# A change to a kernel

A Trainium2 kernel in raw Bass. Each change is traced through the code before it is run; then its result is given, and at the end why.

## The inputs

From the reference program:

~~~python
D_MODEL = 1024
BATCH = 1
SEQ = 512
DEPTH = 1
CHUNK = 64
Q_BLOCK = 128
N_MEM = 256
EPS = 1e-6
SB_HD = 128
SB_HEADS = D_MODEL // SB_HD
SB_W = SB_HEADS * SB_HD
ML_HEADS = 4
ML_HD = D_MODEL // ML_HEADS
ML_W = ML_HEADS * ML_HD
X_HEADS = 4
X_HD = D_MODEL // X_HEADS
X_W = X_HEADS * X_HD
CONV_W = 4
D_FF = 4 * D_MODEL
N_BRANCH = 3
IN_SIZES = (SB_W, SB_W, SB_W, ML_W, ML_W, ML_W, ML_W, ML_HEADS, ML_HEADS, X_W, N_BRANCH * D_MODEL)
IN_SPLITS = tuple(int(v) for v in np.cumsum(IN_SIZES)[:-1])
N_IN = int(sum(IN_SIZES))
GRID_W = 64
CTX_LEN = 256
N_BRANCH_2 = 4
MIX_WIDTH = D_MODEL // N_BRANCH_2
POOL_WINDOWS = (2, 4, 8, 16)
POOL_GROUPS = len(POOL_WINDOWS)
FNET_GROUPS = 4
HYENA_ORDER = 2
HYENA_BANDS = 16
HYENA_POS_DIM = 1 + 2 * HYENA_BANDS
HYENA_FILTER_HIDDEN = 64
HYENA_DECAY_TARGET = 1e-2
HYENA_FAST_DECAY = 0.3
HYENA_SLOW_DECAY = 1.5
HYENA_DECAY_SHIFT = 0.05
SHORT_CONV = 3
NA_HEAD_DIM = 64
NA_HEADS = MIX_WIDTH // NA_HEAD_DIM
NA_WIN_H = 8
def setup_inputs(seed=0):
    out = dict(first_inputs(seed))
    for name, value in second_inputs(seed + 1).items():
        if name != "x":
            out[name + "_2"] = value
    return out
def setup_inputs(seed=0):
    import zlib
    import numpy as np
    out = dict(_drawn_inputs(seed))
    spreads = {}
    factors = {'g_mix': 4.226,
     'b_gate': 8.0,
     'conv_b': 64.0,
     'ml_norm_g': 8.0,
     'g_mem': 8.0,
     'q_norm_g': 8.0,
     'k_norm_g': 8.0,
     'g_mlp': 3.335,
     'ctx_2': 6.533,
     'c_ctx_2': 3.08,
     'b_mod_2': 8.0,
     'norm1_g_2': 8.0,
     'norm2_g_2': 40.668,
     'pool_scale_2': 59.437,
     'hyena_conv_b_2': 29.659,
     'hyena_filt_w1_2': 6.187,
     'hyena_filt_b1_2': 8.0,
     'hyena_filt_w2_2': 5.972,
     'hyena_filt_b2_2': 8.0,
     'hyena_filt_w3_2': 5.218,
     'hyena_filt_b3_2': 39.774,
     'hyena_freq_2': 8.0,
     'na_rpb_2': 200.0,
     'ffn_conv_b_2': 200.0,
     'final_norm_g_2': 25.722}
    for name, (base, spread) in spreads.items():
        noise = np.random.default_rng([zlib.crc32(name.encode()), seed]).standard_normal(out[name].shape)
        drawn = base * np.exp(spread * noise) if base else spread * noise
        out[name] = jnp.asarray(drawn.astype(out[name].dtype))
    for name, factor in factors.items():
        out[name] = (out[name] * factor).astype(out[name].dtype)
    return out
~~~

## The kernel

This version passes the check below. Parts that the changes do not touch are left out, as marked.

~~~python
from contextlib import ExitStack
import numpy as np
import concourse.bass as bass
from concourse import mybir
F32 = mybir.dt.float32
F32R = mybir.dt.float32r
ALU = mybir.AluOpType
ACT = mybir.ActivationFunctionType
AX = mybir.AxisListType.X
P = 128
D = 1024
KT = D // P
S = 512
TT = S // P
M = 256
MT = M // P
EPS = 1e-6
# ... lines 18 to 21 left out
MIX = 256
GATES2 = 4
NA_HEADS, NA_HD = 4, 64
GRID = 64
# ... lines 26 to 37 left out
COL_AT, NCOLS = {}, 0
for _name, _n in COLS:
    COL_AT[_name] = NCOLS
# ... lines 41 to 72 left out
        self.prog, self.n, self.chunks = prog, n, chunks
        self.bodies, self.per, self.base, self.marks, self.heads = {}, {}, {}, {}, {}
class Engine:
    def __init__(self, prog, sem):
        self.prog, self.steps, self.counter = prog, [], Counter(sem)
# ... lines 78 to 115 left out
        self.loop, self.marks, self.chunk = None, {}, 0
# ... lines 117 to 124 left out
    def mark(self, name, event):
        (self.loop.marks if self.loop else self.marks)[name] = event
        return event
    def last(self, name):
        if self.loop is None:
            return Last(self.marks.get(name))
        if name in self.loop.marks:
            return Last(self.loop.marks[name])
        return Last(self.marks.get(name), pending=self.loop, name=name)
# ... lines 134 to 140 left out
        self.chunk = first + chunks * n
# ... lines 142 to 161 left out
class Machine:
    def __init__(self, nc, total_chunks, stream):
        self.nc, self.prog, self.total, self.stream, self.loaded = nc, Program(), total_chunks, stream, 0
        sem = nc.alloc_semaphore
        self.pe, self.act, self.dve = (Engine(self.prog, sem(n)) for n in ("pe_done", "act_done", "dve_done"))
        self.pool, self.sp = (Engine(self.prog, sem(n)) for n in ("pool_done", "sp_done"))
        self.raw_in = [Counter(sem(f"raw_in{s}"), 16) for s in range(SLOTS)]
        self.hi_split, self.lo_split, self.used = (Counter(sem(n)) for n in ("hi_split", "lo_split", "chunk_used"))
        self.base = -(-nc.sbuf_base // 32) * 32 if isinstance(nc.sbuf_base, int) else 16896
        at = self.place
# ... lines 172 to 174 left out
        self.bank = [nc.alloc_psum_tensor(f"bank{b}", [P, 512], F32) for b in range(8)]
    def place(self, name, kib, shape, dtype=F32):
        return self.nc.alloc_sbuf_tensor_at(name, shape, dtype, offset=self.base + int(kib * 1024))
# ... lines 178 to 185 left out
    def take(self, matmuls, *waits, later=None):
        c, slot = self.prog.chunk, self.prog.chunk % SLOTS
        self.prog.chunk += 1
        if self.prog.loop or c + LEAD < self.total:
            if later is None:
                self.split_high(c + LEAD)
            else:
                later.append(lambda: self.split_high(c + LEAD))
        return self.pe.do(lambda e, j: matmuls(e, j, self.whi[slot], self.wlo[slot]),
                          self.chunk_event(self.lo_split, c), *waits, counter=self.used)
# ... lines 196 to 231 left out
    def fetch(self, name, dst, src, *waits):
        self.load_chunks(self.prog.chunk + SLOTS)
        return self.sp.do(lambda e, j: e.dma_start(dst, src), *waits, counter=Counter(self.nc.alloc_semaphore(name), 16))
    def bank_free(self, b):
        return self.prog.last(f"bank{b} free")
    def free_bank(self, b, event):
        self.prog.mark(f"bank{b} free", event)
    def product_tile(self, b, hi, lo, *waits, cols=S, later=None):
        def mm(e, j, whi, wlo):
            out = self.bank[b][:, 0:cols]
            for k in range(KT):
                w = slice(k * P, (k + 1) * P)
                e.matmul(out, whi[:, w], hi[:, k, 0:cols], start=(k == 0), stop=False)
                e.matmul(out, whi[:, w], lo[:, k, 0:cols], start=False, stop=False)
                i = e.matmul(out, wlo[:, w], hi[:, k, 0:cols], start=False, stop=(k == KT - 1))
            return i
        return self.take(mm, self.bank_free(b), *waits, later=later)
    def product_rows(self, banks, hi, lo, k0, nk, width, total_k, *waits):
        def mm(e, j, whi, wlo):
            for t, b in enumerate(banks):
                tok = slice(t * P, (t + 1) * P)
                out = self.bank[b][:, 0:width]
                for n in range(nk):
                    k, w = k0 + n, slice(n * width, (n + 1) * width)
                    e.matmul(out, hi[:, k, tok], whi[:, w], start=(k == 0), stop=False)
                    e.matmul(out, lo[:, k, tok], whi[:, w], start=False, stop=False)
                    i = e.matmul(out, hi[:, k, tok], wlo[:, w], start=False, stop=(k == total_k - 1))
            return i
        if k0 == 0:
            waits = (*waits, *(self.bank_free(b) for b in banks))
        return self.take(mm, *waits)
    def split(self, hi, lo, src, *waits):
        a = self.act.do(lambda e, j: e.activation(hi(j), src(j), ACT.Copy), *waits)
        return self.dve.do(lambda e, j: e.tensor_tensor(lo(j), src(j), hi(j).bitcast(F32), ALU.subtract), a)
def program(nc, t):
    plan = stream_plan()
    m = Machine(nc, len(plan), t["stream"])
    pe, act, dve, pool, sp = m.pe, m.act, m.dve, m.pool, m.sp
    prog, last, mark, place, bank = m.prog, m.prog.last, m.prog.mark, m.place, m.bank
    consts = place("consts", 48, [P, len(CONSTS), P])
    cols = place("cols", 53.5, [P, NCOLS])
    small = place("small", 55, [P, 256])
    C = {n: consts[:, i, :] for i, n in enumerate(CONSTS)}
    ident, ones = C["ident"], C["ones"]
    epsc = small[:, 255:256]
    def col(name, i=0):
        return cols[:, COL_AT[name] + i:COL_AT[name] + i + 1]
    hhi, hlo = place("hhi", 56, [P, KT, S], F32R), place("hlo", 72, [P, KT, S], F32R)
# ... lines 280 to 283 left out
    mod = place("mod", 206.625, [P, 48, 2])
# ... lines 285 to 329 left out
    def run_all(steps):
        for step in steps:
            step()
        steps.clear()
    def raw_tile(b, dst, *waits, on_act=None):
        w = m.product_tile(b, hhi, hlo, h_ready, later=on_act)
        store = lambda: m.free_bank(b, act.do(lambda e, j: e.activation(dst(j), bank[b][:], ACT.Copy), w, *waits))
# ... lines 337 to 340 left out
    def dve_now():
        return Event(dve.counter, dve.counter.n)
    def act_now():
        return Event(act.counter, act.counter.n)
    def pe_now():
        return Event(pe.counter, pe.counter.n)
    def used_now():
        return Event(m.used, m.used.n)
    sq = [place(f"sqa{i}", 120 + 2 * i, [P, S]) for i in range(2)]
    norm(x0, S, hhi, hlo, lambda k: col("g_mix", k), None, sq, place("ra", 124, [P, S]), got_x)
    h_ready = dve_now()
# ... lines 352 to 359 left out
    def tiles_to(dst, scale, hi, lo, base=0, cols_=S, count=SLOTS):
# ... lines 361 to 367 left out
        for k0 in range(0, KT, nk):
            w = m.product_rows(list(range(toks)), hi, lo, k0, nk, width, KT, h_ready)
        for tt in range(toks):
# ... lines 371 to 377 left out
    CUT = [0, 512, 896, 1152, 1280]
# ... lines 379 to 392 left out
        on_act, on_dve = [], []
# ... lines 394 to 504 left out
    for tt in range(TT):
# ... lines 506 to 541 left out
    def ml_head():
# ... lines 543 to 547 left out
            def scores(e, j, c=c):
                for k in range(2):
                    i = e.matmul(bank[4 + c][:, 0:S - P * c], kst2[:, k, c * P:(c + 1) * P], mq[:, j * 2 + k, c * P:S],
                                 start=(k == 0), stop=(k == 1))
                return i
            sc = pe.do(scores, ks, m.bank_free(4 + c))
        mark("ml kst read", sc)
        on_act, on_dve = [], []
# ... lines 556 to 559 left out
        for c in range(TT):
            a = act.do(lambda e, j, c=c: e.activation(wgt[:, diag(c)], dg[:, c, :], ACT.Exp, bias=small[:, bass.ds(j + c * 4, 1)]),
                       d, ac, last("wgt read"))
            if c < TT - 1:
                a = act.do(lambda e, j, c=c: e.activation(wgt[:, CUT[c] + P:CUT[c + 1]], bank[3][:, (c + 1) * P:S], ACT.Exp,
                                                          bias=small[:, bass.ds(j + c * 4, 1)]))
# ... lines 566 to 573 left out
        for i in range(TT):
            def sums(e, j, i=i):
                for c in range(i + 1):
                    at = CUT[c] + (i - c) * P
# ... lines 578 to 587 left out
            a2 = act.do(lambda e, j, i=i: e.activation(hst[:, i, :], hm[:, j, i, :], ACT.Square, accum_out=small[:, bass.ds(j + (32 + i * 4), 1)]), a, last("hst read"))
# ... lines 589 to 599 left out
    def ml_out():
# ... lines 601 to 603 left out
        for c in range(2):
            def turn(e, j, c=c):
# ... lines 606 to 608 left out
            tr = pe.do(turn, x, m.bank_free(4 + c))
# ... lines 610 to 634 left out
    def mem_tiles(dst, hi, lo, ready, scale=None):
# ... lines 636 to 641 left out
        for k0 in range(0, KT, 2):
            w = m.product_rows([0, 1], memhi, memlo, k0, 2, 512, KT, mem_ready)
        for tt in range(MT):
# ... lines 645 to 685 left out
    def x_head():
        qs = dve.do(lambda e, j: e.tensor_copy(xqst[:], xq[:, bass.ds(j * 2, 2), :]), rq_set, last("xqst read"))
        vs = dve.do(lambda e, j: e.tensor_copy(xvst[:], xv[:, :, bass.ds(j * X_HD, X_HD)]), last("xvst read"))
        for tt in range(TT):
# ... lines 690 to 696 left out
        on_act, on_dve = [], []
# ... lines 698 to 701 left out
        for tt in range(TT):
            a = act.do(lambda e, j, tt=tt: e.activation(xp[:, tt, :], bank[4 + tt][:, 0:M], ACT.Exp, bias=nb[:, tt:tt + 1],
                                                        scale=small[:, bass.ds(j * 4 + (68 + tt), 1)], accum_out=rsum[:, tt:tt + 1]), x, last("xp read"))
# ... lines 705 to 709 left out
        for tt in range(TT):
            x2 = dve.do(lambda e, j, tt=tt: e.tensor_scalar(xp[:, tt, :], xp[:, tt, :], rinv[:, tt:tt + 1], None, ALU.mult), x)
        for mt in range(MT):
            def turn(e, j, mt=mt):
# ... lines 714 to 716 left out
            tr = pe.do(turn, x2, m.bank_free(4 + mt))
# ... lines 718 to 723 left out
            def out(e, j, c=c):
                for mt in range(MT):
                    i = e.matmul(bank[6 + c][:], xvst[:, mt, c * P:(c + 1) * P], xpt[:, mt, :], start=(mt == 0), stop=(mt == MT - 1))
                return i
# ... lines 728 to 737 left out
    def split_all(hi, lo, src, n, *waits):
        def body():
            m.split(lambda j: hi[:, j, :], lambda j: lo[:, j, :], lambda j: src[:, j, :], *waits)
# ... lines 741 to 744 left out
    def add_tiles(hi, lo, ready, *waits):
# ... lines 746 to 754 left out
    h_ready = dve_now()
# ... lines 756 to 768 left out
    def down(hi, lo, nk, ready, finish):
        for n in range(nk // 2):
            def mm(e, j, whi, wlo, n=n):
# ... lines 772 to 781 left out
    for half in range(2):
# ... lines 783 to 785 left out
        prog.loop_of(2, HALF // 2, lambda: down(uhi, ulo, HALF, u_ready, lambda o, w: dve.do(
            lambda e, j: e.tensor_tensor(resid[:, j * 4 + o, :], bank[o][:], resid[:, j * 4 + o, :], ALU.add), w)))
    ff_done = used_now()
    gsc = small[:, 100:148]
    x = dve_now()
    for w in range(2):
        x = dve.do(lambda e, j, w=w: e.tensor_tensor(mod[:, :, w], mod[:, :, w], cols[:, COL_AT["b_mod"]:COL_AT["b_mod"] + 48], ALU.add), x)
    SH1, SC1, G1, SH2, SC2, G2 = range(0, 48, 8)
# ... lines 794 to 812 stand in the diff
        f = cols[0:64, COL_AT["freq"]:COL_AT["freq"] + 1]
        x = dve.do(lambda e, j: e.tensor_scalar(fa[:], ps, bias, f, ALU.add, ALU.mult), *waits)
        x = dve.do(lambda e, j: e.tensor_scalar(fb[:], fa[:], 1.0 / TWO_PI, ROUND, ALU.mult, ALU.add), x)
        x = dve.do(lambda e, j: e.tensor_scalar(fb[:], fb[:], -ROUND, None, ALU.add), x)
        for part in TWO_PI_PARTS:
# ... lines 818 to 863 stand in the diff
                for f in range(2):
                    for k in range(TT):
                        w = slice((f * TT + k) * P, (f * TT + k + 1) * P)
                        e.matmul(bank[2 * n + f][:], whi[:, w], hi[:, k, :], start=(k == 0), stop=False)
                        e.matmul(bank[2 * n + f][:], whi[:, w], lo[:, k, :], start=False, stop=False)
                        i = e.matmul(bank[2 * n + f][:], wlo[:, w], hi[:, k, :], start=False, stop=(k == TT - 1))
                return i
# ... lines 871 to 926 stand in the diff
        def twice(dst, a_, w, x):
            return dve.do(lambda e, j: e.tensor_tensor(dst[:, 2 * w - 1:pn], a_[:, 2 * w - 1:pn], a_[:, w - 1:pn - w], ALU.add), x)
        if i == 0:
            x = twice(s2t, pin, 1, x)
            x4 = twice(s4t, s2t, 2, x)
            lo_, lo_off, hi_, hi_off = s2t, 0, s4t, 1
        else:
            x = twice(s2t, pin, 1, x)
            x = twice(s4t, s2t, 2, x)
            x = twice(s2t, s4t, 4, x)
            x4 = twice(s4t, s2t, 8, x)
            lo_, lo_off, hi_, hi_off = s2t, 3, s4t, 7
# ... lines 939 to 952 stand in the diff
            y = pe.do(lambda e, j, tt=tt, i=i: e.matmul(bank[4 + tt][:, i * 256:(i + 1) * 256], pj[:, FNET + i, tt * P:(tt + 1) * P], cs64[:],
# ... lines 954 to 960 stand in the diff
                    w = slice(kk * 512, (kk + 1) * 512)
                    vhi, vlo = parts(2 * n + kk, i)
                    e.matmul(bank[i][:], vhi, whi[:, w], start=(s == 0 and n == 0 and kk == 0), stop=False)
# ... lines 964 to 970 stand in the diff
            return vh[:, k, w], vl[:, k, w]
        return part
    for s in range(2):
        for n in range(2):
            w = position_chunk(s, n, fourier_part(s), v_ready)
    for i in range(2):
# ... lines 977 to 996 stand in the diff
    zh, zl = place("hy_zh", 154, [P, TT, MIX], F32R), place("hy_zl", 158, [P, TT, MIX], F32R)
    ych, ycl, yc = place("hy_ych", 154, [P, TT, MIX], F32R), place("hy_ycl", 158, [P, TT, MIX], F32R), place("hy_yc", 158, [P, TT, MIX])
    ysh, ysl, ys = place("hy_ysh", 162, [P, TT, MIX], F32R), place("hy_ysl", 166, [P, TT, MIX], F32R), place("hy_ys", 166, [P, TT, MIX])
    zc, zs = place("hy_zc", 170, [P, TT, MIX]), place("hy_zs", 174, [P, TT, MIX])
    t2 = place("hy_t2", 51, [P, 2, MIX])
    nvst = place("na_nvst", 49.5, [P, TT + MT, NA_HD])
    qz = [[place(f"na_q{hh}{i}", 136 + 0.5 * (2 * hh + i), [P, P]) for i in range(2)] for hh in range(2)]
    sc = place("na_sc", 192, [P, S + M])
    pr = place("na_p", 195, [P, S + M])
# ... lines 1006 to 1023 stand in the diff
                        for k in range(TT):
                            w = slice((f * TT + k) * P, (f * TT + k + 1) * P)
                            out = bank[n][:, f * MIX:(f + 1) * MIX]
                            e.matmul(out, whi[:, w], zh[:, k, :], start=(k == 0), stop=False, skip_group_check=True)
# ... lines 1028 to 1061 stand in the diff
        yield
    for hh in range(2):
# ... lines 1064 to 1115 stand in the diff
    prog.loop_of(2, 8, mixers)
    mixed, mixed_pe = (dve_now(), act_now()), (used_now(), pe_now())
    yhi2, ylo2 = place("yhi2", 154, [P, 8, S], F32R), place("ylo2", 170, [P, 8, S], F32R)
    for i, src in enumerate((POOL, POOL + 1, FNET, FNET + 1, HY, HY + 1, NQ, NQ + 1)):
        m.split(lambda j, i=i: yhi2[:, i, :], lambda j, i=i: ylo2[:, i, :], lambda j, src=src: pj[:, src, :], *mixed, *mixed_pe)
    y_ready = dve_now()
    mghi, mglo = place("mghi", 104, [P, KT, S], F32R), place("mglo", 120, [P, KT, S], F32R)
# ... lines 1123 to 1125 left out
    def merge_tiles():
        for u in range(4):
# ... lines 1128 to 1131 left out
            def mm(e, j, whi, wlo):
# ... lines 1133 to 1163 left out
    h_ready = dve_now()
# ... lines 1165 to 1194 left out
    for half in range(2):
        down(fhi, flo, FFN_TILES, f_ready, lambda o, w, half=half: gated_add(G2)(o, lambda j: half * 4 + o, w))
    done = used_now()
# ... lines 1198 to 1213 left out
def stream_plan():
    plan = []
# ... lines 1216 to 1252 left out
    tiles("w_mod", 32 * P, 16)
    tiles("w_x_proj", 0, 8)
    tiles("w_out", 0, 8)
    for half in range(2):
        tiles("w_ff1", half * 2 * D, 16)
        for g in range(2):
# ... lines 1259 to 1272 stand in the diff
        for mat in ("cos1", "sin1"):
            for n in range(2):
                plan.append((mat, "pairs", 2 * n, P))
        for mat in ("cos1", "sin1"):
            rows(mat, 0, 512, 1, TT)
    for i in range(KT):
# ... lines 1279 to 1289 left out
def shape_constants():
    f = np.float32
    r = np.arange(P)
    before = (r[:, None] < r[None, :])
# ... lines 1294 to 1308 left out
    lo, hi = np.clip(n[None] - win[:, None] // 2, 0, S), np.clip(n[None] - win[:, None] // 2 + win[:, None], 0, S)
# ... lines 1310 to 1315 left out
    window = np.exp(-t * np.abs(deltas)) + f(0.05)
# ... lines 1317 to 1321 left out
def kernel(**inputs):
# ... lines 1323 to 1333 left out
    parts = {
# ... lines 1335 to 1353 left out
    plan = stream_plan()
    stream = np.empty((len(plan), P, CHUNK), f)
    for dst, (name, ks, first, width) in zip(stream, plan):
# ... lines 1357 to 1362 left out
    def turned(x, n):
        return np.ascontiguousarray(x.reshape(n, KT, P).transpose(2, 1, 0))
    pool_w = np.zeros((P, 2, P), f)
    for g in range(4):
        at = 64 * (g % 2)
# ... lines 1368 to 1384 left out
~~~

## The check

Each version is built for the chip and then run in the instruction-level simulator with its race detector on. The run must end, and the outputs must be finite and agree with the reference within bounds. A version can fail by a data race, a semaphore race, a deadlock, NaN or inf, wrong values, a read of memory that it has not written, or a refusal by the build. The simulator fills memory that was never written with NaN and refuses most reads of bytes that still belong to an earlier tile. The race detector takes semaphore waits and drains, with what follows from them, as order. Queue order serves between TensorE's matmuls and transposes, except in the row-tile case below; on another engine it does not order a compute instruction's write after an earlier compute instruction's read, whatever the distance. It also counts as data races, when nothing orders them, two engines on one PSUM bank and 32-partition quadrant, reads included; two matmuls from different row tiles of one tiling mode into one bank and quadrant; and two Pool instructions in which different Q7 cores both read or both write the same 16 partitions, the cores being counted from each operand's start partition. A wait on an engine's compute instruction covers its earlier compute instructions. Most reads of SBUF or PSUM bytes last written under another tensor's name are refused, padding included.

## Change 1, to the kernel above

~~~diff
--- before.py
+++ after.py
@@ -794,19 +794,36 @@
     for at, which, gain, scale in ((0, 0, "norm1_g", SC1), (8, 1, "norm1_g", SC1), (16, 0, "norm2_g", SC2)):
         mod_ready = dve.do(lambda e, j, at=at, which=which, gain=gain, scale=scale: e.scalar_tensor_tensor(
             gsc[:, at:at + 8], mod[:, scale:scale + 8, which], 1.0, cols[:, COL_AT[gain]:COL_AT[gain] + 8], ALU.add, ALU.mult), x)
-    feats = place("feats", 106, [33, S])
-    fw1, fw2, fw3 = place("fw1", 108, [33, 64]), place("fw2", 108.25, [64, 64]), place("fw3", 108.5, [65, 1024])
-    fh1, fh2 = place("fh1", 112.5, [64, S]), place("fh2", 114.5, [65, S])
-    fa, fb = place("fa", 116.5, [64, S]), place("fb", 118.5, [64, S])
-    filt = place("filt", 120.5, [P, TT, 1024])
-    window = place("window", 138, [P, TT, MIX])
-    fabs = place("fabs", 142, [P, 1024])
-    fnorm = place("fnorm", 146, [P, 512])
-    psum_, pdif = place("fsum", 148, [P, TT, 512]), place("fdif", 156, [P, TT, 512])
-    fsh, fsl, fdh, fdl = (place(n, k, [P, TT, 512], F32R) for n, k in (("fsh", 164), ("fsl", 172), ("fdh", 180), ("fdl", 188)))
+    ctx = place("ctx", 104, [P, KT, M])
+    chi, clo = place("ctxhi", 112, [P, KT, M], F32R), place("ctxlo", 120, [P, KT, M], F32R)
+    kctx = place("kctx", 198.25, [P, 2, M])
+    vctx = place("vctx", 200.25, [P, MT, MIX])
+    sqc = [place(f"sqc{i}", 128 + i, [P, M]) for i in range(2)]
+    got_ctx = m.fetch("in_ctx", ctx[:], t["ctxT"], ff_done)
+    norm(ctx, M, chi, clo, lambda k: gsc[:, 8 + k:9 + k], lambda k: mod[:, SH1 + k, 1:2], sqc, place("rc", 130, [P, M]), got_ctx, mod_ready)
+    ctx_ready = dve_now()
+    for i in range(2):
+        b = prog.chunk % 4
+        w = m.product_tile(b, chi, clo, ctx_ready, cols=M)
+        m.free_bank(b, act.do(lambda e, j, i=i, b=b: e.activation(kctx[:, i, :], bank[b][:, 0:M], ACT.Copy), w))
+    for k0 in (0, 4):
+        w = m.product_rows([0, 1], chi, clo, k0, 4, MIX, KT, ctx_ready)
+    for tt in range(MT):
+        m.free_bank(tt, act.do(lambda e, j, tt=tt: e.activation(vctx[:, tt, :], bank[tt][:, 0:MIX], ACT.Copy), w))
+    ctx_done = used_now()
+    feats = place("feats", 156, [33, S])
+    fw1, fw2, fw3 = place("fw1", 158, [33, 64]), place("fw2", 158.25, [64, 64]), place("fw3", 158.5, [65, 1024])
+    fh1, fh2 = place("fh1", 162.5, [64, S]), place("fh2", 164.5, [65, S])
+    fa, fb = place("fa", 166.5, [64, S]), place("fb", 168.5, [64, S])
+    filt = place("filt", 138, [P, TT, 1024])
+    window = place("window", 192, [P, TT, MIX])
+    fabs = place("fabs", 188, [P, 1024])
+    fnorm = place("fnorm", 154, [P, 512])
+    psum_, pdif = place("fsum", 164, [P, TT, 512]), place("fdif", 180, [P, TT, 512])
+    fsh, fsl, fdh, fdl = (place(n, k, [P, TT, 512], F32R) for n, k in (("fsh", 156), ("fsl", 164), ("fdh", 172), ("fdl", 180)))
     kr, ks_ = place("hy_kr", 138, [P, TT, 512]), place("hy_ks", 146, [P, TT, 512])
     kt_ = place("hy_kt", 196, [P, 512])
-    got = [m.fetch(f"in_f{i}", dst, t[src], ff_done) for i, (dst, src) in enumerate(
+    got_f = [m.fetch(f"in_f{i}", dst, t[src], ff_done) for i, (dst, src) in enumerate(
         ((feats[:], "feats"), (fw1[:], "filt_w1"), (fw2[:], "filt_w2"), (fw3[:], "filt_w3"), (window[:], "window")))]
     one_row = dve.do(lambda e, j: e.memset(fh2[64:65, :], 1.0), ff_done)
     def sine(dst, ps, bias, *waits):
@@ -818,46 +835,55 @@
             x = dve.do(lambda e, j, part=part: e.scalar_tensor_tensor(fa[:], fb[:], -part, fa[:], ALU.mult, ALU.add), x)
         x = dve.do(lambda e, j: e.tensor_scalar(fa[:], fa[:], PI_BELOW, -PI_BELOW, ALU.min, ALU.max), x)
         return act.do(lambda e, j: e.activation(dst, fa[:], ACT.Sin), x)
-    p1 = pe.do(lambda e, j: e.matmul(bank[4][0:64, :], fw1[:], feats[:], start=True, stop=True), got[0], got[1], m.bank_free(4))
-    s1 = sine(fh1[:], bank[4][0:64, :], cols[0:64, COL_AT["filt_b1"]:COL_AT["filt_b1"] + 1], p1)
-    p2 = pe.do(lambda e, j: e.matmul(bank[5][0:64, :], fw2[:], fh1[:], start=True, stop=True), s1, got[2], m.bank_free(5))
-    s2 = sine(fh2[0:64, :], bank[5][0:64, :], cols[0:64, COL_AT["filt_b2"]:COL_AT["filt_b2"] + 1], p2)
-    m.free_bank(4, s2)
-    m.free_bank(5, s2)
-    for tt in range(TT):
-        for half in range(2):
-            b = 4 + half
-            p3 = pe.do(lambda e, j, tt=tt, half=half, b=b: e.matmul(bank[b][:], fh2[:, tt * P:(tt + 1) * P], fw3[:, half * 512:(half + 1) * 512],
-                                                                    start=True, stop=True), s2, one_row, got[3], m.bank_free(b))
-            for dd in range(2):
-                x = dve.do(lambda e, j, tt=tt, half=half, b=b, dd=dd: e.tensor_tensor(
-                    filt[:, tt, half * 512 + dd * MIX:half * 512 + (dd + 1) * MIX], bank[b][:, dd * MIX:(dd + 1) * MIX], window[:, tt, :], ALU.mult), p3, got[4])
-            m.free_bank(b, x)
-        a = act.do(lambda e, j, tt=tt: e.activation(fabs[:], filt[:, tt, :], ACT.Abs), x, last("fabs read"))
-        for half in range(2):
-            b = 6 + half
-            n = pe.do(lambda e, j, tt=tt, half=half, b=b: e.matmul(bank[b][:], ones, fabs[:, half * 512:(half + 1) * 512],
-                                                                   start=(tt == 0), stop=(tt == TT - 1)), a, *([m.bank_free(b)] if tt == 0 else []))
-        mark("fabs read", n)
-    filt_made = x
-    for o in range(2):
-        a = act.do(lambda e, j, o=o: e.activation(fnorm[:, o * MIX:(o + 1) * MIX], bank[6 + o][:, 0:MIX], ACT.Copy), n)
-        x = dve.do(lambda e, j, o=o: e.scalar_tensor_tensor(fnorm[:, o * MIX:(o + 1) * MIX], bank[6 + o][:, MIX:2 * MIX], EPS,
-                                                            fnorm[:, o * MIX:(o + 1) * MIX], ALU.add, ALU.add), a)
-        m.free_bank(6 + o, x)
-    inv = dve.do(lambda e, j: e.reciprocal(fnorm[:], fnorm[:]), x)
-    hf = filt[:].rearrange("p t (o d c) -> p t o d c", o=2, d=2)
-    z0 = None
-    for o in range(2):
-        z0 = dve.do(lambda e, j, o=o: e.memset(filt[0:1, 0, o * 512 + MIX:(o + 1) * 512], 0.0), n, filt_made)
-    for tt in range(TT):
+    def filters(made):
+        p1 = pe.do(lambda e, j: e.matmul(bank[4][0:64, :], fw1[:], feats[:], start=True, stop=True), got_f[0], got_f[1], m.bank_free(4))
+        s1 = sine(fh1[:], bank[4][0:64, :], cols[0:64, COL_AT["filt_b1"]:COL_AT["filt_b1"] + 1], p1)
+        yield
+        p2 = pe.do(lambda e, j: e.matmul(bank[5][0:64, :], fw2[:], fh1[:], start=True, stop=True), s1, got_f[2], m.bank_free(5))
+        s2 = sine(fh2[0:64, :], bank[5][0:64, :], cols[0:64, COL_AT["filt_b2"]:COL_AT["filt_b2"] + 1], p2)
+        m.free_bank(4, s2)
+        m.free_bank(5, s2)
+        yield
+        def absolute_sum(tt, ready):
+            for half in range(2):
+                b = 6 + half
+                n = pe.do(lambda e, j, half=half, b=b: e.matmul(bank[b][:], ones, fabs[:, half * 512:(half + 1) * 512],
+                                                                start=(tt == 0), stop=(tt == TT - 1)), ready, *([m.bank_free(b)] if tt == 0 else []))
+            mark("fabs read", n)
+            return n
+        for tt in range(TT):
+            for half in range(2):
+                b = 4 + half
+                p3 = pe.do(lambda e, j, tt=tt, half=half, b=b: e.matmul(bank[b][:], fh2[:, tt * P:(tt + 1) * P], fw3[:, half * 512:(half + 1) * 512],
+                                                                        start=True, stop=True), s2, one_row, got_f[3], m.bank_free(b))
+                for dd in range(2):
+                    x = dve.do(lambda e, j, tt=tt, half=half, b=b, dd=dd: e.tensor_tensor(
+                        filt[:, tt, half * 512 + dd * MIX:half * 512 + (dd + 1) * MIX], bank[b][:, dd * MIX:(dd + 1) * MIX], window[:, tt, :], ALU.mult), p3, got_f[4])
+                m.free_bank(b, x)
+            a = act.do(lambda e, j, tt=tt: e.activation(fabs[:], filt[:, tt, :], ACT.Abs), x, last("fabs read"))
+            yield
+            n = absolute_sum(tt, a)
+        filt_made = x
         for o in range(2):
-            cs = slice(o * MIX, (o + 1) * MIX)
-            fo, ba = slice(o * 512, o * 512 + MIX), slice(o * 512 + MIX, (o + 1) * 512)
-            x = dve.do(lambda e, j, tt=tt, cs=cs, fo=fo, ba=ba: e.tensor_tensor(psum_[:, tt, cs], filt[:, tt, fo], filt[:, tt, ba], ALU.add), z0)
-            x = dve.do(lambda e, j, tt=tt, cs=cs, fo=fo, ba=ba: e.tensor_tensor(pdif[:, tt, cs], filt[:, tt, fo], filt[:, tt, ba], ALU.subtract), z0)
-    m.split(lambda j: fsh[:], lambda j: fsl[:], lambda j: psum_[:], x)
-    sd = m.split(lambda j: fdh[:], lambda j: fdl[:], lambda j: pdif[:], x)
+            a = act.do(lambda e, j, o=o: e.activation(fnorm[:, o * MIX:(o + 1) * MIX], bank[6 + o][:, 0:MIX], ACT.Copy), n)
+            x = dve.do(lambda e, j, o=o: e.scalar_tensor_tensor(fnorm[:, o * MIX:(o + 1) * MIX], bank[6 + o][:, MIX:2 * MIX], EPS,
+                                                                fnorm[:, o * MIX:(o + 1) * MIX], ALU.add, ALU.add), a)
+            m.free_bank(6 + o, x)
+        yield
+        inv = dve.do(lambda e, j: e.reciprocal(fnorm[:], fnorm[:]), x)
+        for o in range(2):
+            z0 = dve.do(lambda e, j, o=o: e.memset(filt[0:1, 0, o * 512 + MIX:(o + 1) * 512], 0.0), n, filt_made)
+        for tt in range(TT):
+            for o in range(2):
+                cs = slice(o * MIX, (o + 1) * MIX)
+                fo, ba = slice(o * 512, o * 512 + MIX), slice(o * 512 + MIX, (o + 1) * 512)
+                x = dve.do(lambda e, j, tt=tt, cs=cs, fo=fo, ba=ba: e.tensor_tensor(psum_[:, tt, cs], filt[:, tt, fo], filt[:, tt, ba], ALU.add), z0)
+                x = dve.do(lambda e, j, tt=tt, cs=cs, fo=fo, ba=ba: e.tensor_tensor(pdif[:, tt, cs], filt[:, tt, fo], filt[:, tt, ba], ALU.subtract), z0)
+        yield
+        m.split(lambda j: fsh[:], lambda j: fsl[:], lambda j: psum_[:], x)
+        split_done = m.split(lambda j: fdh[:], lambda j: fdl[:], lambda j: pdif[:], x)
+        norm_done = act.do(lambda e, j: e.activation(kt_[:], fnorm[:], ACT.Copy, scale=1.0 / S), inv)
+        made.extend((split_done, norm_done))
     def spectrum(dst, hi, lo):
         for n in range(2):
             def mm(e, j, whi, wlo, n=n):
@@ -871,56 +897,21 @@
             w = m.take(mm, sd, *[m.bank_free(2 * n + f) for f in range(2)])
             for f in range(2):
                 m.free_bank(2 * n + f, dve.do(lambda e, j, n=n, f=f: e.tensor_tensor(dst[:, 2 * n + f, :], bank[2 * n + f][:], kt_[:], ALU.mult), w, kn_set))
-    kn_set = act.do(lambda e, j: e.activation(kt_[:], fnorm[:], ACT.Copy, scale=1.0 / S), inv)
-    spectrum(kr, fsh, fsl)
-    spectrum(ks_, fdh, fdl)
-    spectra = dve_now()
-    ctx = place("ctx", 104, [P, KT, M])
-    chi, clo = place("ctxhi", 112, [P, KT, M], F32R), place("ctxlo", 120, [P, KT, M], F32R)
-    kctx = place("kctx", 198.25, [P, 2, M])
-    vctx = place("vctx", 200.25, [P, MT, MIX])
-    sqc = [place(f"sqc{i}", 128 + i, [P, M]) for i in range(2)]
-    got_ctx = m.fetch("in_ctx", ctx[:], t["ctxT"], spectra, used_now())
-    spec_done = used_now()
-    norm(ctx, M, chi, clo, lambda k: gsc[:, 8 + k:9 + k], lambda k: mod[:, SH1 + k, 1:2], sqc, place("rc", 130, [P, M]), got_ctx, mod_ready)
-    ctx_ready = dve_now()
-    for i in range(2):
-        b = prog.chunk % 4
-        w = m.product_tile(b, chi, clo, ctx_ready, cols=M)
-        m.free_bank(b, act.do(lambda e, j, i=i, b=b: e.activation(kctx[:, i, :], bank[b][:, 0:M], ACT.Copy), w))
-    for k0 in (0, 4):
-        w = m.product_rows([0, 1], chi, clo, k0, 4, MIX, KT, ctx_ready)
-    for tt in range(MT):
-        m.free_bank(tt, act.do(lambda e, j, tt=tt: e.activation(vctx[:, tt, :], bank[tt][:, 0:MIX], ACT.Copy), w))
-    ctx_done = used_now()
     sqd = [place(f"sqd{i}", 104 + 2 * i, [P, S]) for i in range(2)]
     norm(resid, S, hhi, hlo, lambda k: gsc[:, k:k + 1], lambda k: mod[:, SH1 + k, 0:1], sqd, place("rd", 108, [P, S]), dve_now(), ctx_done, act_now())
     h_ready = dve_now()
     pj = place("proj", 104, [P, 14, S])
     nv = place("na_v", 132, [P, TT, MIX])
     POOL, FNET, HY, NQ, NK = 0, 2, 4, 10, 12
-    h_written = act_now()
-    for i in range(14):
-        b = prog.chunk % 4
-        w = m.product_tile(b, hhi, hlo, h_ready)
-        m.free_bank(b, act.do(lambda e, j, i=i, b=b: e.activation(pj[:, i, :], bank[b][:], ACT.Copy), w))
-    for k0 in (0, 4):
-        w = m.product_rows([0, 1, 2, 3], hhi, hlo, k0, 4, MIX, KT, h_ready)
-    for tt in range(TT):
-        m.free_bank(tt, act.do(lambda e, j, tt=tt: e.activation(nv[:, tt, :], bank[tt][:, 0:MIX], ACT.Copy), w))
-    pj_done = act_now()
     LEFT = 8
-    spec_done = used_now()
-    plin = [place(f"pl{i}", 154 + 2.25 * i, [P, S + 2 * LEFT]) for i in range(3)]
-    counts = place("counts", 160.75, [P, S])
-    pw = place("pool_w", 162.75, [P, 2, P])
-    cs64 = place("cs64", 172, [P, 2 * P])
-    got_counts = m.fetch("in_counts", counts[:], t["pool_counts"][0], spec_done, pj_done)
-    got_pw = m.fetch("in_pw", pw[:], t["pool_w"], spec_done, pj_done)
-    got_cs = m.fetch("in_cs", cs64[:], t["cs64"], spec_done, pj_done)
-    for i in range(2):
+    plin = [place(f"pl{i}", 172 + 2.25 * i, [P, S + 2 * LEFT]) for i in range(3)]
+    counts = place("counts", 178.75, [P, S])
+    pw = place("pool_w", 180.75, [P, 2, P])
+    got_counts = [m.fetch("in_counts", counts[:], t["pool_counts"][0], ff_done)]
+    got_pw = m.fetch("in_pw", pw[:], t["pool_w"], ff_done)
+    def pooling(i, stored):
         pin, s2t, s4t = plin
-        x = dve.do(lambda e, j: e.memset(pin[:, 0:LEFT], 0.0), pj_done, spec_done, last("pool read"))
+        x = dve.do(lambda e, j: e.memset(pin[:, 0:LEFT], 0.0), stored, last("pool read"))
         x = dve.do(lambda e, j: e.memset(pin[:, S + LEFT:S + 2 * LEFT], 0.0), last("pool read"))
         x = dve.do(lambda e, j, i=i: e.tensor_copy(pin[:, LEFT:S + LEFT], pj[:, POOL + i, :]), x)
         pn = S + 2 * LEFT
@@ -939,14 +930,59 @@
         x = x4
         for part, buf, off in ((slice(0, 64), lo_, lo_off), (slice(64, P), hi_, hi_off)):
             x = dve.do(lambda e, j, part=part, buf=buf, off=off: e.tensor_tensor(
-                counts[part, :], buf[part, LEFT + off:LEFT + off + S], counts[part, :], ALU.mult), x, got_counts)
+                counts[part, :], buf[part, LEFT + off:LEFT + off + S], counts[part, :], ALU.mult), x, got_counts[i])
         x = dve.do(lambda e, j, i=i: e.tensor_tensor(counts[:], counts[:], pj[:, POOL + i, :], ALU.subtract), x)
-        y = pe.do(lambda e, j, i=i: e.matmul(bank[4 + i][:], pw[:, i, :], counts[:], start=True, stop=True), x, got_pw, m.bank_free(4 + i))
+        yield
+        yield
+        y = pe.do(lambda e, j: e.matmul(bank[4 + i][:], pw[:, i, :], counts[:], start=True, stop=True), x, got_pw, m.bank_free(4 + i))
         x = dve.do(lambda e, j, i=i: e.tensor_scalar(pj[:, POOL + i, :], bank[4 + i][:], col("pool_scale", i), None, ALU.mult), y)
         m.free_bank(4 + i, x)
         mark("pool read", x)
         if i == 0:
-            got_counts = m.fetch("in_counts1", counts[:], t["pool_counts"][1], y)
+            got_counts.append(m.fetch("in_counts1", counts[:], t["pool_counts"][1], y))
+        yield
+    hpad = place("hy_pad", 203, [P, S + 2])
+    dve.do(lambda e, j: e.memset(hpad[:, 0:1], 0.0), ff_done)
+    pad_zero = dve.do(lambda e, j: e.memset(hpad[:, S + 1:S + 2], 0.0), ff_done)
+    def short_convolution(i, stored):
+        x = dve.do(lambda e, j: e.tensor_scalar(pj[:, HY + i, :], hpad[:, 0:S], col("hy_conv_w", i), col("hy_conv_b", i), ALU.mult, ALU.add), stored)
+        for tap in (1, 2):
+            x = dve.do(lambda e, j, tap=tap: e.scalar_tensor_tensor(pj[:, HY + i, :], hpad[:, tap:tap + S], col("hy_conv_w", 6 * tap + i),
+                                                                    pj[:, HY + i, :], ALU.mult, ALU.add), x)
+        mark("hpad read", x)
+    made = []
+    filter_steps = filters(made)
+    beside = [filter_steps]
+    for i in range(14):
+        for steps in list(beside):
+            if next(steps, "done") == "done":
+                beside.remove(steps)
+        b = prog.chunk % 4
+        w = m.product_tile(b, hhi, hlo, h_ready)
+        if HY <= i < NQ:
+            stored = act.do(lambda e, j, b=b: e.activation(hpad[:, 1:S + 1], bank[b][:], ACT.Copy), w, pad_zero, last("hpad read"))
+            short_convolution(i - HY, stored)
+        else:
+            stored = act.do(lambda e, j, i=i, b=b: e.activation(pj[:, i, :], bank[b][:], ACT.Copy), w)
+        m.free_bank(b, stored)
+        if i == POOL:
+            beside.append(pooling(0, stored))
+        elif i == POOL + 4:
+            beside.append(pooling(1, tile1_stored))
+        elif i == POOL + 1:
+            tile1_stored = stored
+    for k0 in (0, 4):
+        w = m.product_rows([0, 1, 2, 3], hhi, hlo, k0, 4, MIX, KT, h_ready)
+    for tt in range(TT):
+        m.free_bank(tt, act.do(lambda e, j, tt=tt: e.activation(nv[:, tt, :], bank[tt][:, 0:MIX], ACT.Copy), w))
+    pj_done = act_now()
+    sd, kn_set = made
+    spectrum(kr, fsh, fsl)
+    spectrum(ks_, fdh, fdl)
+    spectra = dve_now()
+    spec_done = used_now()
+    cs64 = place("cs64", 172, [P, 2 * P])
+    got_cs = m.fetch("in_cs", cs64[:], t["cs64"], spec_done, pj_done)
     vh, vl = place("fn_vh", 164, [P, TT, 512], F32R), place("fn_vl", 154, [P, TT, 512], F32R)
     for tt in range(TT):
         for i in range(2):
@@ -954,7 +990,7 @@
                                                         start=(i == 0), stop=(i == 1), skip_group_check=True), pj_done, got_cs, m.bank_free(4 + tt))
         m.free_bank(4 + tt, m.split(lambda j, tt=tt: vh[:, tt, :], lambda j, tt=tt: vl[:, tt, :], lambda j, tt=tt: bank[4 + tt][:], y))
     v_ready = dve_now()
-    def position_chunk(s, n, parts, ready):
+    def position_chunk(s, n, parts, ready, later=None):
         def mm(e, j, whi, wlo):
             for i in range(2):
                 for kk in range(2):
@@ -964,7 +1000,7 @@
                     e.matmul(bank[i][:], vlo, whi[:, w], start=False, stop=False)
                     ins = e.matmul(bank[i][:], vhi, wlo[:, w], start=False, stop=(s == 1 and n == 1 and kk == 1))
             return ins
-        return m.take(mm, ready, *([m.bank_free(0), m.bank_free(1)] if s == n == 0 else []))
+        return m.take(mm, ready, *([m.bank_free(0), m.bank_free(1)] if s == n == 0 else []), later=later)
     def fourier_part(s):
         def part(k, i):
             w = slice(i * 256 + s * P, i * 256 + (s + 1) * P)
@@ -977,20 +1013,11 @@
         fnet_out = act.do(lambda e, j, i=i: e.activation(pj[:, FNET + i, :], bank[i][:], ACT.Copy), w)
         m.free_bank(i, fnet_out)
     fnet_done = used_now()
-    hpad = place("hy_pad", 203, [P, S + 2])
     NE = 2 * ROWS - 2
     bias = place("na_bias", 178, [P, NA_HEADS, NE * GRID])
     hide = place("na_hide", 192, [P, NE * GRID])
     got_hide = m.fetch("in_hide", hide[:], t["na_hide"], pj_done, spec_done)
     got_bias = m.fetch("in_bias", bias[:], t["rpb"], pj_done, spec_done)
-    x = dve.do(lambda e, j: e.memset(hpad[:, 0:1], 0.0), pj_done)
-    x = dve.do(lambda e, j: e.memset(hpad[:, S + 1:S + 2], 0.0), pj_done)
-    for i in range(6):
-        a = act.do(lambda e, j, i=i: e.activation(hpad[:, 1:S + 1], pj[:, HY + i, :], ACT.Copy), x)
-        x = dve.do(lambda e, j, i=i: e.tensor_scalar(pj[:, HY + i, :], hpad[:, 0:S], col("hy_conv_w", i), col("hy_conv_b", i), ALU.mult, ALU.add), a)
-        for tap in (1, 2):
-            x = dve.do(lambda e, j, i=i, tap=tap: e.scalar_tensor_tensor(pj[:, HY + i, :], hpad[:, tap:tap + S], col("hy_conv_w", 6 * tap + i),
-                                                                         pj[:, HY + i, :], ALU.mult, ALU.add), x)
     for h in range(NA_HEADS):
         x = dve.do(lambda e, j, h=h: e.tensor_tensor(bias[:, h, :], bias[:, h, :], hide[:], ALU.add), got_hide, got_bias)
     mix_in = x
@@ -1006,18 +1033,22 @@
     prt = place("na_pt", 202.5, [P, TT + MT, P])
     nmx, nnb, nsum, ninv = (small[:, i:i + 1] for i in (160, 161, 162, 163))
     def hyena_order():
+        turned = []
         for i, b in enumerate((2, 0)):
             def turn(e, j, i=i, b=b):
                 for tt in range(TT):
                     ins = e.transpose(bank[b][:, tt * P:(tt + 1) * P], pj[:, HY + i, tt * P:(tt + 1) * P], ident)
                 return ins
-            tr = pe.do(turn, mix_in, last("hyena z made"), m.bank_free(b))
+            turned.append(pe.do(turn, mix_in, last("hyena z made"), m.bank_free(b)))
+        yield
+        for i, b in enumerate((2, 0)):
             zsrc = lambda j, b=b: bank[b][:].rearrange("p (t c) -> p t c", t=TT)
             m.free_bank(b, m.split(lambda j, i=i: zh[:, :, i * P:(i + 1) * P], lambda j, i=i: zl[:, :, i * P:(i + 1) * P], zsrc,
-                                   tr, fnet_done, last("hyena y read")))
+                                   turned[i], fnet_done, last("hyena y read")))
         z_ready = dve_now()
         yield
         for dst in (zc, zs):
+            on_act, used = [], []
             for n in range(2):
                 def mm(e, j, whi, wlo, n=n):
                     for f in range(2):
@@ -1028,34 +1059,46 @@
                             e.matmul(out, whi[:, w], zl[:, k, :], start=False, stop=False, skip_group_check=True)
                             ins = e.matmul(out, wlo[:, w], zh[:, k, :], start=False, stop=(k == TT - 1), skip_group_check=True)
                     return ins
-                w = m.take(mm, z_ready, m.bank_free(n))
+                used.append(m.take(mm, z_ready, m.bank_free(n), later=on_act))
+            yield
+            for n in range(2):
                 m.free_bank(n, act.do(lambda e, j, dst=dst, n=n: e.activation(dst[:, 2 * n:2 * n + 2, :], bank[n][:].rearrange("p (f c) -> p f c", f=2), ACT.Copy),
-                                      w, fnet_done, last("spectrum read")))
-                if n:
-                    yield
+                                      used[n], fnet_done, last("spectrum read")))
+            run_all(on_act)
+            zdone, w = act_now(), used[-1]
+            yield
         def times(y, a1, b1, a2, b2, op, g, *waits):
             cs = lambda j: bass.ds(j * MIX, MIX)
             x = dve.do(lambda e, j: e.tensor_tensor(y[:, g, :], a1[:, g, :], b1[:, g, cs(j)], ALU.mult), *waits)
             x = dve.do(lambda e, j: e.tensor_tensor(t2[:], a2[:, g, :], b2[:, g, cs(j)], ALU.mult), x)
             mark("spectrum read", x)
             return dve.do(lambda e, j: e.tensor_tensor(y[:, g, :], y[:, g, :], t2[:], op), x)
-        zdone = act_now()
-        for (a1, b1, a2, b2, op, hi, lo, y) in ((zc, kr, zs, ks_, ALU.subtract, ych, ycl, yc), (zc, ks_, zs, kr, ALU.add, ysh, ysl, ys)):
+        def product(a1, b1, a2, b2, op, hi, lo, y):
             for g in (slice(0, 2), slice(2, 4)):
                 x = times(y, a1, b1, a2, b2, op, g, zdone, w, last("hyena y read"))
-            m.split(lambda j, hi=hi: hi[:], lambda j, lo=lo: lo[:], lambda j, y=y: y[:], x)
-            yield
+            return m.split(lambda j: hi[:], lambda j: lo[:], lambda j: y[:], x)
         def part(hi, lo):
             return lambda k, i: (hi[:, k, i * P:(i + 1) * P], lo[:, k, i * P:(i + 1) * P])
-        ready = dve_now()
-        for s, parts in enumerate((part(ych, ycl), part(ysh, ysl))):
-            for n in range(2):
-                w = position_chunk(s, n, parts, ready)
+        yield
+        ready = product(zc, kr, zs, ks_, ALU.subtract, ych, ycl, yc)
+        yield
+        on_act = []
+        for n in range(2):
+            position_chunk(0, n, part(ych, ycl), ready, on_act)
+        yield
+        run_all(on_act)
+        ready = product(zc, ks_, zs, kr, ALU.add, ysh, ysl, ys)
+        yield
+        for n in range(2):
+            w_out = position_chunk(1, n, part(ysh, ysl), ready, on_act)
             yield
-        mark("hyena y read", w)
+            run_all(on_act)
+            if n == 0:
+                yield
+        mark("hyena y read", w_out)
         for i in range(2):
             x = dve.do(lambda e, j, i=i: e.scalar_tensor_tensor(pj[:, HY + i, :], pj[:, HY + i, :], colj("hy_skip", j * 2 + i), bank[i][:],
-                                                                ALU.mult, ALU.add), w)
+                                                                ALU.mult, ALU.add), w_out)
             m.free_bank(i, x)
             x = dve.do(lambda e, j, i=i: e.tensor_tensor(pj[:, HY + i, :], pj[:, HY + i, :], pj[:, j * 2 + (HY + 2 + i), :], ALU.mult), x)
         mark("hyena z made", x)
@@ -1064,52 +1107,65 @@
         for i in range(2):
             q_zero = dve.do(lambda e, j, hh=hh, i=i: e.memset(qz[hh][i][:], 0.0), pj_done, spec_done)
     def mixers():
-        hyena = hyena_order()
-        next(hyena, None)
-        def attention_tile(hh, tq):
+        def scores(hh, tq):
             ph, at, q = slice(64 * hh, 64 * hh + 64), slice(tq * P, (tq + 1) * P), qz[hh][tq % 2]
             qs = dve.do(lambda e, j: e.tensor_copy(q[ph, :], pj[ph, j + NQ, at]), mix_in, q_zero, last(f"q{hh}{tq % 2} read"))
             s1 = pe.do(lambda e, j: e.matmul(bank[4][:], q[:], pj[:, j + NK, :], start=True, stop=True), qs, m.bank_free(4))
             s2 = pe.do(lambda e, j: e.matmul(bank[5][:, 0:M], q[:], kctx[:, j, :], start=True, stop=True), qs, m.bank_free(5))
-            if tq == 0:
-                act.do(lambda e, j: e.activation(nvst[:, 0:TT, :], nv[:, :, bass.ds(j * 2 * NA_HD + hh * NA_HD, NA_HD)], ACT.Copy),
-                            last("nvst read"))
-                act.do(lambda e, j: e.activation(nvst[:, TT:TT + MT, :], vctx[:, :, bass.ds(j * 2 * NA_HD + hh * NA_HD, NA_HD)], ACT.Copy))
-            next(hyena, None)
-            x = dve.do(lambda e, j: e.scalar_tensor_tensor(sc[:, 0:S], bank[4][:], NA_HD ** -0.5, bias[:, j * 2 + hh, (TT - 1 - tq) * 2 * GRID:(TT - 1 - tq) * 2 * GRID + S],
+            mark(f"q{hh}{tq % 2} read", s2)
+            return s1, s2
+        def stage_values(hh):
+            act.do(lambda e, j: e.activation(nvst[:, 0:TT, :], nv[:, :, bass.ds(j * 2 * NA_HD + hh * NA_HD, NA_HD)], ACT.Copy), last("nvst read"))
+            return act.do(lambda e, j: e.activation(nvst[:, TT:TT + MT, :], vctx[:, :, bass.ds(j * 2 * NA_HD + hh * NA_HD, NA_HD)], ACT.Copy))
+        def softmax(hh, tq, s1, s2):
+            rows_at = (TT - 1 - tq) * 2 * GRID
+            x = dve.do(lambda e, j: e.scalar_tensor_tensor(sc[:, 0:S], bank[4][:], NA_HD ** -0.5, bias[:, j * 2 + hh, rows_at:rows_at + S],
                                                            ALU.mult, ALU.add), s1, mix_in, last("na sc read"))
             m.free_bank(4, x)
-            a = act.do(lambda e, j: e.activation(sc[:, S:S + M], bank[5][:, 0:M], ACT.Copy, scale=NA_HD ** -0.5), s2, last("na sc read"), mix_in)
-            m.free_bank(5, a)
-            x = dve.do(lambda e, j: e.tensor_reduce(nmx, sc[:], AX, ALU.max), a, x)
+            x = dve.do(lambda e, j: e.tensor_scalar(sc[:, S:S + M], bank[5][:, 0:M], NA_HD ** -0.5, None, ALU.mult), s2)
+            m.free_bank(5, x)
+            x = dve.do(lambda e, j: e.tensor_reduce(nmx, sc[:], AX, ALU.max), x)
             x = dve.do(lambda e, j: e.tensor_scalar(nnb, nmx, -1.0, None, ALU.mult), x, last("na sc read"))
             a = act.do(lambda e, j: e.activation(pr[:], sc[:], ACT.Exp, bias=nnb, accum_out=nsum), x, last("na p read"))
             mark("na sc read", a)
             x = dve.do(lambda e, j: e.reciprocal(ninv, nsum), a)
-            x = dve.do(lambda e, j: e.tensor_scalar(pr[:], pr[:], ninv, None, ALU.mult), x)
+            return dve.do(lambda e, j: e.tensor_scalar(pr[:], pr[:], ninv, None, ALU.mult), x)
+        def outputs(hh, tq, probs):
+            ph, at = slice(64 * hh, 64 * hh + 64), slice(tq * P, (tq + 1) * P)
             for b, k0, nk in ((6, 0, TT), (7, TT, MT)):
                 def turn(e, j, b=b, k0=k0, nk=nk):
                     for k in range(nk):
                         ins = e.transpose(bank[b][:, k * P:(k + 1) * P], pr[:, (k0 + k) * P:(k0 + k + 1) * P], ident)
                     return ins
-                tr = pe.do(turn, x, m.bank_free(b))
+                tr = pe.do(turn, probs, m.bank_free(b))
                 a = act.do(lambda e, j, b=b, k0=k0, nk=nk: e.activation(prt[:, k0:k0 + nk, :], bank[b][:, 0:nk * P].rearrange("p (k c) -> p k c", k=nk), ACT.Copy),
                            tr, last("prt read"), mix_in)
                 m.free_bank(b, a)
             mark("na p read", tr)
-            def out(e, j, ph=ph, at=at):
+            return a
+        def weighted(hh, tq, staged):
+            ph, at = slice(64 * hh, 64 * hh + 64), slice(tq * P, (tq + 1) * P)
+            def out(e, j):
                 for k in range(TT + MT):
                     ins = e.matmul(bank[3][ph, at], nvst[:, k, :], prt[:, k, :], start=(k == 0), stop=(k == TT + MT - 1), skip_group_check=True)
                 return ins
-            y = pe.do(out, a, m.bank_free(3))
+            y = pe.do(out, staged, m.bank_free(3))
             mark("prt read", y)
-            if tq == TT - 1:
-                mark("nvst read", y)
-            mark(f"q{hh}{tq % 2} read", s2)
+            mark("nvst read", y)
             return y
-        for hh in range(2):
-            for tq in range(TT):
-                y = attention_tile(hh, tq)
+        hyena = hyena_order()
+        steps = [(hh, tq) for hh in range(2) for tq in range(TT)]
+        scored = scores(*steps[0])
+        for n, (hh, tq) in enumerate(steps):
+            if tq == 0:
+                stage_values(hh)
+            next(hyena, None)
+            probs = softmax(hh, tq, *scored)
+            if n + 1 < len(steps):
+                scored = scores(*steps[n + 1])
+            staged = outputs(hh, tq, probs)
+            next(hyena, None)
+            y = weighted(hh, tq, staged)
         m.free_bank(3, act.do(lambda e, j: e.activation(pj[:, j + NQ, :], bank[3][:], ACT.Copy), y))
         for _ in hyena:
             pass
@@ -1259,14 +1315,14 @@
             for n in range(FF_TILES // 4):
                 k = half * (FF_TILES // 2) + 2 * n
                 plan.append(("w_ff2", [k, k + 1], g * 512, 512))
-    for mat in ("cos0", "sin0"):
-        for n in range(2):
-            plan.append((mat, "pairs", 2 * n, P))
     k_at = MIX * 6
     tiles("w_in_2", k_at, 2)
     rows("w_in_2", k_at + MIX, MIX, 1)
     tiles("w_in_2", 0, 14)
     rows("w_in_2", k_at + MIX, MIX, 1)
+    for mat in ("cos0", "sin0"):
+        for n in range(2):
+            plan.append((mat, "pairs", 2 * n, P))
     for mat in ("fcos", "fsin"):
         rows(mat, 0, 512, 1, TT)
     for order in range(2):
~~~

### Trace

1. Hunks in order, no judgement.
 - Hunk 1 moves the ctx block (ctx 104, chi 112, clo 120, sqc 128, rc 130, kctx 198.25, vctx 200.25) ahead of the filter work, and re-places the filter buffers: feats 156, fw1 to fw3 158 to 162.5, fh1 162.5, fh2 164.5, fa 166.5, fb 168.5, filt 138, window 192, fabs 188, fnorm 154, fsum 164, fdif 180, fsh 156, fsl 164, fdh 172, fdl 180.
 - Hunk 2 turns the filter code into a generator `filters(made)` using banks 4 to 7.
 - Hunk 3 moves the spectra after the projections, makes pooling a generator, and places plin at 172, counts at 178.75 and pool_w at 180.75.
 - Hunk 4 adds the `beside` interleave over 14 tiles, puts hpad at 203 with the short convolution inside the tile loop, then the spectra and cs64.
 - Hunks 5 and 6 add `later` to `position_chunk`.
 - Hunk 7 drops the old hpad block.
 - Hunks 8 to 10 re-stage the hyena steps (banks 0 to 2).
 - Hunk 11 pipelines attention (banks 3 to 7).
 - Hunk 12 moves the cos0/sin0 chunks in `stream_plan`.

2. Stream order. Code takes ctx tiles (2), ctx rows (2), 14 tiles, rows (2), then the spectra (4), then fcos. The plan now lists `tiles("w_in_2", k_at, 2)`, rows, 14 tiles, rows, cos0/sin0, fcos/fsin. The two agree, so no wrong weights come from there.

3. ctx block. `got_ctx` waits `ff_done`, a count of the last chunk used, so the PE reads of the earlier operands are over. chi and clo end at 128, sqc ends at 130, rc at 131. The later norm, whose sqd is at 104, waits `ctx_done` and `act_now()`. pj at 104 to 132 is written only after that norm's results have been multiplied. Ordered.

4. Filter buffers against each other. fsum 164–172 lies over fh2, fa and fb. Are their readers done? The sum ops wait z0, z0 waits n, and n follows every p3 on PE; p3 waits s2, the last reader of fa. Closed. fsl is on fsum exactly, and fdl on fdif exactly, so the subtraction in `split` is elementwise in place. fsh 156–164 lies over feats, fw and fh1, whose last readers are PE matmuls before n. fdh 172–180 and fdif 180–188 reach into the pool buffers, which needs the interleave run by hand.

5. Bytes per partition. plin: three of 528*4 = 2112 B at 172, 174.25 and 176.5, ending near 178.56. counts: 2048 B, 178.75–180.75. pool_w: 2*128*4 = 1024 B, 180.75–181.75. fdif: 4*512*4 = 8 KiB, 180–188; its tt = 0 row is 180–182. So the first rows of fdif cover 0.75 KiB of counts and all of pool_w.

6. Filter generator, one step per tile i, at the head of each iteration.
 - i=0: p1, s1. i=1: p2, s2. i=2: tt=0.
 - i=3: sum 0, tt=1. i=4: sum 1, tt=2. i=5: sum 2, tt=3.
 - i=6: sum 3 and fnorm, then `yield`.
 - i=7: inv, z0, and the `psum_`/`pdif` loop.
 - i=8: the two splits and `norm_done`.

7. Pool generator. `pooling(0, stored)` is appended at the end of i=0. It does its DVE part at i=1, the empty second `yield` at i=2, the matmul, bank 4 result and in_counts1 fetch at i=3, and ends at i=4. `pooling(1, tile1_stored)` is appended at the end of i=4: DVE part at i=5, empty step at i=6, and its matmul `pw[:, i, :], counts[:]` at i=7. `got_counts[1]` exists since i=3, so no index error arises.

8. Question: at i=7, does the pool matmul come before the pdif writes? `list(beside)` holds filter_steps first, then pooling(1). The DVE writes `pdif[:, tt, cs]` are therefore placed on the DVE queue before `y` is placed on PE, and before the DVE `tensor_scalar` that waits y. That tensor_scalar cannot hold back pdif, since it follows it in the DVE queue.

9. Other waits of the pdif writes: z0, which waits `n` (sum 3, issued at i=6) and `filt_made`; inv waits fnorm's x. Earlier in the DVE queue, at i=6, `short_convolution(2, stored)` waits tile 6's ACT store, which waits tile 6's product. That product precedes y on PE. All of these events are earlier than y, so none covers it.

10. Waits of y: x (counts subtract at i=5), got_pw, and `bank_free(5)`, last marked at i=5. None covers a pdif write either. `split_high` calls up to here come from takes of tiles 0 to 6, issued before y. No printed chain joins the pair in either direction. The body of `Engine.do` is left out, but it is handed no event for y here.

11. Which way does it fall in time? PE runs tile 6 and then y straight on, with its waits long met. DVE first does the three convolution ops of tile 6, then inv, two memsets and a sum before the first pdif write. So y probably reads the right bytes first, and the name refusal is not met. The pair remains a DVE write against a PE read of the same SBUF bytes with no order. The Trainium skill's big-picture page says the engines run in parallel and synchronise only through semaphores, so issue order across the two gives nothing.

12. pooling(0) for comparison: its matmul is at i=3, and the DVE result waiting y precedes every pdif write in the DVE queue, so its reads are covered. At i=8 the fdh split on ACT waits x, the last pdif write, which precedes the tensor_scalar, but it writes 172–180 and so also touches counts 178.75–180. Its ACT activation waits only x of the sum loop, again not y: a second unordered pair of the same kind.

13. Remaining places. hpad: the next store waits `last("hpad read")`, and the pad edges are written first under `pad_zero`. Attention: the next q write waits its read mark; bank 4 and 5 are freed by the softmax; nvst restaging waits `nvst read`; prt waits its own mark. hyena: the bank 0 and 2 transposes wait bank_free, and the z split waits `hyena y read`. The second sc part now comes from DVE with bank 5 in PSUM as its only tensor input, which is legal. No fault seen there.

14. Weighing: the unordered pair at i=7 is present on every schedule, since it depends on emission order alone and not on timing. A refused read of renamed bytes would need DVE to overtake PE, which is unlikely here. The forecast is a data race between fdif (and fdh) and pool_w/counts.

Verdict before the run: it fails with a data race (chance of passing: 5 in 100).

### Result

The version failed with a data race.

~~~text
RaceCondition: Single-core race (core 0)
WRITE(fdif_159) without proper synchronization with prior op READ(counts_175) which is PE instruction #6256, but this WRITE is only synchronized with PE instructions through #6255.
Prior Instruction I-3870 :  PE Matmult wait:S[in_pw]>=16 out=[dt.float32@bank5_set:[[512, 128], [1, 512]]] in=[dt.float32@counts_175_set:[[512, 128], [1, 512]], dt.float32@pool_w_176_set+128:[[256, 128], [1, 128]]] start_tensor_calc=True stop_tensor_calc=True tile_size=(128, 128) tile_position=(0, 0)  update:S[pe_done]++1
Current Instruction I-11407 : DVE TensorTensor wait:S[dve_done]>=712 out=[dt.float32@fdif_159_set:[[2048, 128], [1, 256]]] in=[dt.float32@filt_154_set:[[4096, 128], [1, 256]], dt.float32@filt_154_set+256:[[4096, 128], [1, 256]]] op=AluOpType.subtract  update:S[dve_done]++1
~~~

## Trying a fix

Step 8 found this pair: the `pdif` subtract (`fdif_159`, I-11407) is synchronised with PE only through #6255, while the matmul `y` reading `counts_175` and `pool_w_176` is #6256. The repair must put `y` and its waiting `tensor_scalar` ahead of `filters` in iteration 7.

~~~diff
--- before.py
+++ after.py
@@ -955,5 +955,5 @@
     beside = [filter_steps]
     for i in range(14):
-        for steps in list(beside):
+        for steps in reversed(beside[:]):
             if next(steps, "done") == "done":
                 beside.remove(steps)
~~~

At i=7 the pool matmul and the DVE `tensor_scalar` waiting on `y` are now emitted before `inv`, `z0` and `pdif`. The wait on `z0` covers that `tensor_scalar`, hence `y`; the later ACT write of `fdh` waits on `pdif` and inherits it. At i=3 the bank 4 marks merely alternate in the new order, with no cyclic wait. The main risk is a fault in the spectra, hyena or attention code that the first race hid. Chance of passing: 86 in 100.

The patched version passed the check.

The run confirms that reversing `beside` removes the reported race and that no other fault shows in the check; the patched version was not run on a chip. It cures the fault: `y` and its waiting `tensor_scalar` now precede `pdif` in emission. It gives up some freedom: at i = 7 `inv`, the memsets and the `psum_` sums also queue behind that wait. The "must" in the try is too strict: one more `yield` in `filters` before `inv` would also issue the `pdif` writes after that `tensor_scalar`. A wait on `y` through the event that `pe.do` returns, given to the first `pdif` write, would do as well, but only with `y` issued first, since that event does not exist before that.

## Why change 1 failed

Change 1 placed `fdif` over part of `counts` and all of `pool_w`. At i = 7 it issued the DVE writes of `pdif` before the PE matmul that still had to read those two buffers, with no wait between them.

The deciding rule, that semaphore waits and drains, with what follows from them, order one engine's accesses after another's, is in the check's text; the Trainium skill's architecture page says that the engines synchronise only through semaphores and calls unsynchronised access a real hazard. In the earlier kernel the pool buffers were fetched only after `spec_done, pj_done`, once the filter sums were over. A chip is exposed too; on likely timing PE reads first (not run).

The trace in hindsight. Steps 7 to 10 decided it: running the generators by hand to i = 7 gave the reported pair, and step 10's caution that `Engine.do` is left out is met by the message, which shows no hidden wait.

Step 12 is false in "a second unordered pair of the same kind". At i = 8 the `fdh` write follows tile 7's `stored` on ACT. That store waits tile 7's product, which PE runs after the pool matmul, so the write was ordered already. Step 14's "(and fdh)" repeats this.

Step 1 miscounts the hunks: the diff has eleven, not twelve. The hyena steps are in hunks 8 and 9, attention is in hunk 10 and `stream_plan` in hunk 11; the forecast does not rest on this.

Step 11 rests on a timing guess. The patched version leaves the placements alone and changes only which generator issues first, so the order of issue was enough to mend.

To carry over. When generators interleave work and reuse SBUF ranges, list for each trip which generator issues first, and check that every write over another's buffer is ordered, directly or through other waits, after the last read of the old bytes on the other engine. A read that is issued only later in that same trip cannot be covered by an event returned before it, so the issue order or the placement has to change, or the write has to wait for the count that the read will raise, if neither the read nor anything queued ahead of it on its engine waits, directly or through other engines, for that write or for anything queued behind that write.
